# A change to a kernel

A Trainium2 kernel in Tile. Each change is traced through the code before it is run; then its result is given, and at the end why.

## The inputs

From the reference program:

~~~python
D_MODEL = 1024
BATCH = 1
SEQ = 512
DEPTH = 2
N_META = 16
CHUNK = 64
PAD = CHUNK - N_META
D_FF = 2816
EPS = 1e-6
N_MIXERS = 2
N_RET = (DEPTH + 1) // 2
N_GLA = DEPTH // 2
RET_HEADS = 4
RET_DK = D_MODEL // RET_HEADS
RET_DV = 2 * D_MODEL // RET_HEADS
RET_IN = 2 * D_MODEL + 4 * D_MODEL
ROPE_BASE = 10000.0
GLA_HEADS = 4
GLA_DK = D_MODEL // 2 // GLA_HEADS
GLA_DV = D_MODEL // GLA_HEADS
GLA_RANK = 16
GLA_TAU = 16.0
GLA_HK = GLA_HEADS * GLA_DK
GLA_HV = GLA_HEADS * GLA_DV
GLA_IN = 2 * GLA_HK + 2 * GLA_HV + GLA_RANK
kernel_name = "hybrid_retnet_gla_macaron_meta"
_drawn_inputs = setup_inputs
def setup_inputs(seed: int = 0) -> dict:
    key = jax.random.key(seed)
    ks = jax.random.split(key, 20)
    nrm = lambda k, shape, fan_in: jax.random.normal(k, shape, jnp.float32) * (fan_in ** -0.5)
    gain = lambda k, shape: 1.0 + 0.01 * jax.random.normal(k, shape, jnp.float32)
    return {
        "x": jax.random.normal(ks[0], (BATCH, SEQ, D_MODEL), jnp.float32),
        "meta_tokens": jax.random.normal(ks[1], (N_META, D_MODEL), jnp.float32),
        "norm_ffn1": gain(ks[2], (DEPTH, D_MODEL)),
        "ffn1_w_in": nrm(ks[3], (DEPTH, D_MODEL, 2 * D_FF), D_MODEL),
        "ffn1_w_out": nrm(ks[4], (DEPTH, D_FF, D_MODEL), D_FF),
        "norm_mix": gain(ks[5], (DEPTH, D_MODEL)),
        "norm_ffn2": gain(ks[6], (DEPTH, D_MODEL)),
        "ffn2_w_in": nrm(ks[7], (DEPTH, D_MODEL, 2 * D_FF), D_MODEL),
        "ffn2_w_out": nrm(ks[8], (DEPTH, D_FF, D_MODEL), D_FF),
        "ret_w_in": nrm(ks[9], (N_RET, D_MODEL, RET_IN), D_MODEL),
        "ret_head_norm": gain(ks[10], (N_RET, RET_HEADS, RET_DV)),
        "ret_w_out": nrm(ks[11], (N_RET, RET_HEADS * RET_DV, D_MODEL), RET_HEADS * RET_DV),
        "gla_w_in": nrm(ks[12], (N_GLA, D_MODEL, GLA_IN), D_MODEL),
        "gla_w_gate": nrm(ks[13], (N_GLA, GLA_RANK, GLA_HK), GLA_RANK),
        "gla_b_gate": 0.1 * jax.random.normal(ks[14], (N_GLA, GLA_HK), jnp.float32),
        "gla_head_norm": gain(ks[15], (N_GLA, GLA_HEADS, GLA_DV)),
        "gla_w_out": nrm(ks[16], (N_GLA, GLA_HV, D_MODEL), GLA_HV),
        "final_norm": gain(ks[17], (D_MODEL,)),
    }
def setup_inputs(seed=0):
    import zlib
    import numpy as np
    out = dict(_drawn_inputs(seed))
    spreads = {}
    factors = {'norm_ffn1': 6.463,
     'norm_mix': 3.266,
     'norm_ffn2': 26.076,
     'ret_head_norm': 31.301,
     'gla_b_gate': 3.061,
     'gla_head_norm': 64.0,
     'final_norm': 32.907}
    for name, (base, spread) in spreads.items():
        noise = np.random.default_rng([zlib.crc32(name.encode()), seed]).standard_normal(out[name].shape)
        drawn = base * np.exp(spread * noise) if base else spread * noise
        out[name] = __import__('jax').numpy.asarray(drawn.astype(out[name].dtype))
    for name, factor in factors.items():
        out[name] = (out[name] * factor).astype(out[name].dtype)
    return out
~~~

## The kernel

This version passes the check below. Parts that the changes do not touch are left out, as marked.

~~~python
import collections
from contextlib import ExitStack
import numpy as np
import concourse.bass as bass
import concourse.tile as tile
from concourse import mybir
from concourse._compat import with_exitstack
F32 = mybir.dt.float32
F32R = mybir.dt.float32r
I32 = mybir.dt.int32
AF = mybir.ActivationFunctionType
ALU = mybir.AluOpType
P = 128
HP = P // 2
D = 1024
KD = D // P
NM = 16
T = 528
EPS = 1e-6
NF = 22
GROUPS = ((0, 4), (4, 6), (6, 10), (10, 14), (14, 18), (18, 22))
HALVES = ((0, 264), (264, 528))
GHALVES = ((0, 272), (272, 528))
XHALVES = ((16, 272), (272, 528))
# ... lines 25 to 27 left out
PO = (0, 528, 928, 1200, 1344, 1360)
RB = 4
BY_JT = ((0, 128, 4, 512), (512, 16, 1, 16))
BY_P = ((16, 128, 4, 512), (0, 128, 1, 16))
CW = 1024
PW = 512
AHEAD = 5
HEAD_START = 300
G_F1, G_MIX, G_F2, G_FIN, G_RH, G_GH, G_BG = 0, 16, 32, 48, 56, 72, 80
NG = 84
class Weights:
    UNIT = ("a11", "s2", "s1", "s3", "a12", "s4", "a22")
    FIRST = ("s2", "s1", "a11", "s3", "a12", "s4", "a22")
    def __init__(self, tc, ctx, raw_bufs=4, bufs=7):
        self.nc = tc.nc
        self.raw_pool = ctx.enter_context(tc.tile_pool(name="wraw", bufs=raw_bufs))
        self.pool = ctx.enter_context(tc.tile_pool(name="wsplit", bufs=bufs))
        self.raw_bufs, self.bufs = raw_bufs, bufs
        self.chunks, self.raw = [], {}
        self.plan, self.parts, self.sums = [], {}, {}
        self.loaded = self.done = self.split = self.taken = 0
        self.live = set()
        self.sum_pool = None
    def add(self, key, ap):
# ... lines 52 to 66 left out
            t = self.raw_pool.tile([P, CW], F32, tag="raw", name=f"raw{self.loaded}")
# ... lines 68 to 71 left out
        V = self.nc.vector
# ... lines 73 to 85 left out
    def _split(self, upto):
        oldest = min(self.live, default=self.taken)
        upto = min(upto, len(self.plan), oldest + self.bufs)
        while self.split < upto:
# ... lines 90 to 93 left out
            hi = self.pool.tile([P, PW], F32R, tag="hi", name=f"whi{i}")
            lo = self.pool.tile([P, PW], F32R, tag="lo", name=f"wlo{i}")
# ... lines 96 to 103 left out
    def prime(self, n=None):
        bufs = self.raw_bufs
# ... lines 106 to 108 left out
    def get(self, key):
        i = self.taken
        assert self.plan[i][0] == key, (self.plan[i][0], key)
        n = 1
        while len(key) == len(self.plan[i][0]) and i + n < len(self.plan) and self.plan[i + n][0] == key:
            n += 1
        self.taken += n
        self.live.update(range(i, i + n))
        self._split(i + n)
        return [(j,) + self.parts.pop(j) for j in range(i, i + n)]
    @staticmethod
    def at(w, c):
        _, hi, lo = w[c // PW]
# ... lines 122 to 125 left out
    def free(self, w):
        self.live.difference_update(j for j, _, _ in w)
@with_exitstack
def trunk(ctx, tc, a):
    nc = tc.nc
    V, S, G = nc.vector, nc.scalar, nc.gpsimd
    const = ctx.enter_context(tc.tile_pool(name="const", bufs=1))
    resid = ctx.enter_context(tc.tile_pool(name="resid", bufs=1))
    upool = ctx.enter_context(tc.tile_pool(name="upool", bufs=1))
    tmp = ctx.enter_context(tc.tile_pool(name="tmp", bufs=2))
    acc = ctx.enter_context(tc.tile_pool(name="acc", bufs=2, space=bass.MemoryType.PSUM))
    W = Weights(tc, ctx)
    def plan_ffn(w_in, w_out, layer, which):
# ... lines 139 to 142 left out
        for gi, (f0, f1) in enumerate(GROUPS):
# ... lines 144 to 150 left out
            for f in range(f0, f1, 2):
                for s, o in (("g", 0), ("u", NF)):
                    mine, ds = ds[:per], ds[per:]
# ... lines 154 to 158 left out
    def plan_ro(h):
        for dp in range(4):
            W.add(("ro", h, dp), a["ret_o"][h, dp])
    def plan_ret():
        for h in range(RH):
            for j in (2 * h, 2 * h + 1):
                W.add(("rqk", j), a["ret_in"][j])
            for j in (8 + 2 * h, 8 + 2 * h + 1):
                W.add(("rqk", j), a["ret_in"][j])
            if h:
                plan_ro(h - 1)
# ... lines 170 to 181 stand in the diff
        for p in range(2):
            for h in (2 * p, 2 * p + 1):
                W.add(("gq", h), a["gla_in"][h])
                if h == 0:
                    W.add(("gw",), a["gla_gate"])
                W.add(("gk", h), a["gla_in"][4 + h])
            for h in (2 * p, 2 * p + 1):
                for m in range(2):
                    W.add(("gv", h, m), a["gla_in"][8 + 2 * h + m])
# ... lines 191 to 208 left out
    gains = const.tile([P, NG], F32, name="gains")
# ... lines 210 to 212 left out
    for d in range(1, KD):
        nc.sync.dma_start(xa[:, d:d + 1, :], xT[:, d:d + 1, :])
    W.prime()
    ident = const.tile([P, P], F32, name="ident")
    nc.sync.dma_start(ident, a["tri"][0])
    causal = const.tile([P, P], F32, name="causal")
    nc.sync.dma_start(causal, a["tri"][1])
    ones = const.tile([P, P], F32, name="ones")
# ... lines 221 to 228 stand in the diff
        return tc.high_priority(offset=HEAD_START)
    count = [0]
    pend = collections.deque()
    def later(n, fn):
        pend.append([n, fn])
    def hook():
        W.fetch()
        if pend:
            pend[0][0] -= 1
            if pend[0][0] <= 0:
                pend.popleft()[1]()
    def drain_pending():
        while pend:
            pend.popleft()[1]()
    def mm3(ps, lh, ll, rh, rl, start, stop, **kw):
        nc.tensor.matmul(ps, lhsT=lh, rhs=rh, start=start, stop=False, **kw)
        nc.tensor.matmul(ps, lhsT=lh, rhs=rl, start=False, stop=False, **kw)
        nc.tensor.matmul(ps, lhsT=ll, rhs=rh, start=False, stop=stop, **kw)
    other = {}
    def psum_pool(banks):
        count[0] += 1
        other["banks"], other["turn"] = banks, 0
        return tc.tile_pool(name=f"psum{count[0]}", bufs=1, space=bass.MemoryType.PSUM)
    def acc_tile(name):
        other["turn"] += 1
        if other["banks"] == 2 and other["turn"] % 3 == 0:
            return other["pool"].tile([P, 2, 512], F32, tag="acc", name=name)
        return acc.tile([P, 2, 512], F32, tag="acc", name=name)
    def bank(name):
        return other["pool"].tile([P, 512], F32, tag="bank", name=name, bufs=other["banks"])
    def proj(ps_out, w, off, nk, xh, xl, rng):
        for k in range(nk):
            mm3(ps_out, *W.at(w, off + k * P),
                xh[k][:, rng[0]:rng[1]], xl[k][:, rng[0]:rng[1]], k == 0, k == nk - 1)
    def split(hi, lo, src):
        S.copy(hi, src)
        V.tensor_sub(lo, src, hi.bitcast(F32))
    def rsqrt_rows(sq, parts, width, name, finish):
# ... lines 267 to 278 left out
        dg = tmp.tile([P, T], F32, tag="hf", name=f"dg_{name}")
        V.tensor_tensor(dg[:w, :n].rearrange("p (j t) -> p j t", j=nj),
                        ident[:w, :w].unsqueeze(1).broadcast_to([w, nj, w]),
                        r[:w, :nj].unsqueeze(2).broadcast_to([w, nj, w]), ALU.mult)
        def spread(q):
            bc = bank(f"bc_{name}{q}")
            nc.tensor.matmul(bc[:, :np_], lhsT=ones[:w, :], rhs=dg[:w, q * np_:(q + 1) * np_], start=True, stop=True)
            finish(bc, q)
        return [lambda q=q: spread(q) for q in range(parts)]
    def enter(gcol, by, lag=1):
        count[0] += 1
# ... lines 290 to 299 stand in the diff
            else:
                t = tmp.tile([P, T], F32, tag="sg", name=f"sq_{name}_{d}")
                S.activation(t[:, t0:], x[d][:, t0:], AF.Square)
                V.tensor_add(sq[:, t0:], sq[:, t0:], t[:, t0:])
            if d == KD - 1:
                def st():
# ... lines 306 to 318 stand in the diff
            cols = []
            for b0, w, nb, _ in by:
                for j in range(nb):
                    nc.tensor.matmul(st[:w, col + j:col + j + 1], lhsT=sq[:, b0 + j * w:b0 + (j + 1) * w],
                                     rhs=ones[:, 0:1], start=first, stop=b0 == by[-1][0] and j == nb - 1,
                                     skip_group_check=True)
                    first = False
                cols.append(col)
                col += nb
            dg = tmp.tile([P, T], F32, tag="hf", name=f"dg_{name}")
# ... lines 329 to 343 left out
        feed.scaled, feed.squared, feed.gcol = scaled, squared, gcol
        return feed
    def split_scaled(hi, lo, src, by_row):
        S.activation(hi, src, AF.Copy, scale=by_row)
        V.scalar_tensor_tensor(lo, src, by_row, hi.bitcast(F32), ALU.mult, ALU.subtract)
    def pair(t, halves):
        return t[:, halves[0][0]:halves[1][1]].rearrange("p (b t) -> p b t", b=2)
    def width(halves):
        return halves[0][1] - halves[0][0]
# ... lines 353 to 364 stand in the diff
        su = pool.tile([P, 4, 264], F32, tag="su", name=f"su{name}")
        s1, s5, u2, u3 = (su[:, i, :wd] for i in range(4))
        started = set()
        def quarter(q, into, what):
            w = W.get(key + (q,))
# ... lines 370 to 376 stand in the diff
                    rh, rl = uh[kk][:, r0:r1], ul[kk][:, r0:r1]
                mm3(ps[into], *W.at(w, k * P), rh, rl, k == 0 and into not in started, k == 3, skip_group_check=True)
            started.add(into)
            W.free(w)
            hook()
        for q in (W.FIRST if first else W.UNIT)[:3]:
            quarter(q, *{"a11": ("X", "b11"), "s2": ("Y", "t2"), "s1": ("Z", "t1")}[q])
            with urgent():
                if q == "a11":
                    S.copy(s1, ps["X"])
                elif q == "s1":
                    S.copy(s5, ps["Z"])
                if q == ("a11" if first else "s2"):
                    V.tensor_add(u2, ps["Y"], s1)
        mid()
        quarter("s3", "Y", "t3")
        with urgent():
            V.tensor_add(u3, ps["Y"], s1)
        quarter("a12", "X", "b21")
        with urgent():
            done(0, 0, None, ps["X"])
        quarter("s4", "Z", "b22")
        with urgent():
            done(0, 1, ps["Z"], u2)
            done(1, 1, u3, s5)
        quarter("a22", "Y", "t4")
        with urgent():
            done(1, 0, ps["Y"], s1)
    def ffn(which, layer, halves, gcol, feed, late=False):
# ... lines 406 to 433 stand in the diff
                    for o, view in outs["g"]:
                        V.tensor_mul(view(sg), o, view(rb))
                    S.activation(sg[:, a0:], sg[:, a0:], AF.Silu)
                    for o, view in outs["u"]:
# ... lines 438 to 444 stand in the diff
                hh, hl = [], []
                for f in range(f0, f1 if gi == 0 else f0):
                    ps, outs = {}, {}
                    for s in "gu":
                        w = W.get((which, layer, s, f))
                        if (2 * f + (s == "u")) % 3 < 2:
                            t = acc_tile(f"p{me}{s}{f}")
                            ps[s] = [t[:, hf, :wd] for hf in range(2)]
                            outs[s] = [(t[:, :, :wd], lambda t: pair(t, halves))]
                        else:
                            ps[s] = [bank(f"p{me}{s}{f}{hf}")[:, :wd] for hf in range(2)]
                            outs[s] = [(ps[s][hf], lambda t, hf=hf: t[:, halves[hf][0]:halves[hf][1]])
                                       for hf in range(2)]
                        for hf, (r0, r1) in enumerate(halves):
                            proj(ps[s][hf], w, 0, KD, uh, ul, (r0, r1))
# ... lines 460 to 465 stand in the diff
                    if f:
# ... lines 467 to 475 stand in the diff
                for f in range(f0, f0 if gi == 0 else f1, 2):
                    sg, up = [], []
                    for s in "gu":
                        res = [tiles(s, f + i) for i in range(2)]
                        mine, todo = todo[:per], todo[per:]
                        def done(i, hf, a_, b_):
# ... lines 482 to 511 left out
    def out_steps(name, key, hh, hl, halves, scale, feed, per=1, part=None):
        nk, wd = len(hh), width(halves)
        ws, ps = {}, {}
        def products(d, k0, k1):
# ... lines 516 to 519 left out
            for hf, (r0, r1) in enumerate(halves):
                for k in range(k0, k1):
                    mm3(ps[d][:, hf, :wd], *W.at(ws[d // per], ((d % per) * nk + k) * P),
                        hh[k][:, r0:r1], hl[k][:, r0:r1], k == 0, k == nk - 1)
                if k1 == nk:
                    if hf == 1 and d % per == per - 1:
                        W.free(ws[d // per])
                    hook()
        def step(d):
            if part and d == 0:
                for i in range(2):
                    products(i, 0, part)
# ... lines 532 to 540 stand in the diff
            st()
# ... lines 542 to 548 stand in the diff
            r0, r1 = halves[hf]
            V.scalar_tensor_tensor(x[d][:, r0:r1], ps[d][hf], scale, x[d][:, r0:r1], ALU.mult, ALU.add)
            if d == 0:
                S.activation(sqa[hf][:, :wd], x[0][:, r0:r1], AF.Square)
            else:
                t = tmp.tile([P, T], F32, tag="hf", name=f"sqf{hf}_{d}")
                S.activation(t[:, :wd], x[d][:, r0:r1], AF.Square)
                if (d, hf) == (KD - 1, 1):
                    return t
# ... lines 558 to 569 stand in the diff
                                           ALU.mult, ALU.mult)
                nc.sync.dma_start(out_a[:, 2 * q:2 * q + 2, :], y.rearrange("p (b t) -> p b t", b=2))
        for d in range(KD):
            ws[d] = W.get(key(d))
            if d < KD - tail:
                t = acc_tile(f"pl_{d}")
                ps[d] = [t[:, hf, :wd] for hf in range(2)]
            else:
                ps[d] = [bank(f"pl_{d}")[:, :wd]]
# ... lines 579 to 588 left out
        for d in range(KD - tail, KD):
            ps[d].append((bank(f"pl2_{d}") if d % 2 else acc_tile(f"pl2_{d}")[:, 0, :])[:, :wd])
            r0, r1 = halves[1]
# ... lines 592 to 596 left out
        drain_pending()
        drain_pending()
# ... lines 599 to 609 left out
        for d in range(KD - 2, KD):
            turn(d)
        ms = tmp.tile([P, 8], F32, tag="ms", name="ms_fb")
        V.tensor_scalar(ms[:, :2], st[:, :2], 1.0 / D, EPS, ALU.mult, ALU.add)
        r = tmp.tile([P, 8], F32, tag="r", name="r_fb")
        G.tensor_tensor(r[:, :2], ms[:, :2], half_neg[:, :2], ALU.pow)
# ... lines 616 to 622 stand in the diff
                    V.tensor_scalar(ys, yt[j][:, b, :], r[:, j:j + 1], None, ALU.mult)
                nc.sync.dma_start(a["out_b"][j * P:(j + 1) * P, b * 512:(b + 1) * 512], ys)
    def retention(feed):
        with tc.tile_pool(name="retp", bufs=1) as rp, tc.tile_pool(name="rets", bufs=3) as sp, psum_pool(RB) as pp:
            other["pool"] = pp
# ... lines 628 to 635 stand in the diff
                    tabs[s] = rp.tile([P, 2, T], F32, tag="ph" if s == "q" else "pl", name=f"rope{s}{h}")
                    queue.dma_start(tabs[s], a["rope"][h, i])
            def norm(k):
                if k % 4 == 0:
# ... lines 640 to 651 stand in the diff
                    return [t[:, hf, :wd] for hf in range(2)], [(t[:, :, :wd], lambda o: pair(o, HALVES))]
                ps = [bank(f"{name}{hf}")[:, :wd] for hf in range(2)]
                return ps, [(ps[hf], lambda o, r=r: o[:, r[0]:r[1]]) for hf, r in enumerate(HALVES)]
            def out(h, fd=None, part=None):
                out_proj(f"r{h}", lambda dp: ("ro", h, dp), og[h][0], og[h][1], HALVES, 1.0, fd, per=2, part=part)
            def head(h):
                qk = {}
                def rope(s):
                    outs = []
                    for m in range(2):
                        w = W.get(("rqk", (0 if s == "q" else 8) + 2 * h + m))
                        ps, views = halves_of(f"p{s}{h}{m}", "qk".index(s) * 2 + m)
                        outs.append(views)
                        for hf, r in enumerate(HALVES):
                            proj(ps[hf], w, 0, KD, uh, ul, r)
# ... lines 667 to 676 stand in the diff
                        pa = tmp.tile([P, T], F32, tag="sg", name=f"ra{s}{h}{m}")
                        pb = tmp.tile([P, T], F32, tag="hf", name=f"rb{s}{h}{m}")
                        for t, views, c in ((pa, outs[0], ca), (pb, outs[1], cb)):
                            for o, view in views:
                                V.tensor_mul(view(t), o, view(tab[:, c, :]))
                        V.tensor_tensor(pa, pa, pb, op)
                        qk[s, m] = [rp.tile([P, T], F32R, tag=f"{s}{i}{m}", name=f"{s}{i}{m}_{h}") for i in range(2)]
                        split(qk[s, m][0], qk[s, m][1], pa)
                vt, sgs, v, sc_parts = [], [], [], []
                def values():
                    if h == 0:
                        for m in range(4):
                            w = W.get(("rv", h, m))
                            ps, views = halves_of(f"pv{h}{m}", m)
                            vt.append(rp.tile([P, T], F32, tag=f"gs{m}", name=f"vt{h}{m}"))
                            for hf, r in enumerate(HALVES):
                                proj(ps[hf], w, 0, KD, uh, ul, r)
                                if hf == 1:
                                    W.free(w)
                                hook()
                                if m == 3:
# ... lines 698 to 705 stand in the diff
                        def done(i, hf, p_, q_, m0=m0):
                            o = vt[m0 + i][:, HALVES[hf][0]:HALVES[hf][1]]
                            if p_ is None:
                                S.copy(o, q_)
                            else:
                                V.tensor_add(o, p_, q_)
                        unit(("rv", h, m0), f"rv{h}{m0}", False, HALVES, th, tl, rp, lambda: None, done)
                def turn(j):
# ... lines 714 to 716 left out
                    tv = bank(f"tv{h}{j}")
# ... lines 718 to 743 left out
                def gates(m0, mid, use):
                    mine = [rp.tile([P, T], F32, tag=f"gs{m0 + i}", name=f"gs{h}{m0 + i}") for i in range(2)]
                    def done(i, hf, p_, q_):
                        r0, r1 = HALVES[hf]
                        o = mine[i][:, r0:r1]
                        if p_ is None:
                            S.activation(o, q_, AF.Silu)
                        else:
# ... lines 752 to 758 stand in the diff
                    for m in range(4):
                        po = acc_tile(f"po{h}{m}")
                        for j in range(NJ):
                            j0, jw = j * P, JW[j]
                            for hf, (r0, r1) in enumerate(((0, P), (P, T))):
                                i0 = max(r0, j0)
                                if i0 >= r1:
# ... lines 766 to 779 left out
                def stats(sqs, fin, lag=1):
                    for q, spread in enumerate(rsqrt_rows(sqs, 2, RDV, f"ro{h}", lambda bc, q: fin(bc, *HALVES[q]))):
                        later(1 if q else lag, spread)
                def gain(m):
                    return gains[:, G_RH + 4 * h + m:G_RH + 4 * h + m + 1]
                def result():
                    og[h] = [rp.tile([P, 4, T], F32R, tag="v" + i, name=f"og{i}{h}") for i in "hl"]
# ... lines 787 to 798 stand in the diff
                        steps()
                    gates(0, (lambda: None) if h else steps, lambda *_: None)
                    gates(2, lambda: None, lambda *_: None)
                    def into(m, o, r):
                        V.scalar_tensor_tensor(sgs[m][:, r[0]:r[1]], o, gain(m), sgs[m][:, r[0]:r[1]],
                                               ALU.mult, ALU.mult)
# ... lines 805 to 808 left out
                            t = tmp.tile([P, T], F32, tag="hf", name=f"og{h}{m}{q0}")[:, :q1 - q0]
# ... lines 810 to 833 left out
    def gla(feed):
        with tc.tile_pool(name="glap", bufs=1) as gp, psum_pool(2) as pp:
# ... lines 836 to 854 left out
            Q, K, Km = {}, {}, {}
# ... lines 856 to 872 left out
            pairs = [{}, {}]
            FIRST = (0, 768, 512, 1152)
            def qk_done(t, ps):
                kind, h = t[0], t[1] if len(t) > 1 else 0
                if kind == "gz":
                    drain_pending()
                    z = tmp.tile([P, T], F32, tag="hf", name="gz")
                    for q, (q0, q1) in enumerate(GHALVES):
                        V.tensor_mul(z[:, q0:q1], ps[:, q, :q1 - q0], rb[:, q0:q1])
                    split(zh, zl, z)
                    return
                p, j = h // 2, h % 2
                pr = pairs[p]
                if "Q" not in pr:
                    pr["Q"] = gp.tile([P, 2, 512], F32, tag="Q", name=f"Q{p}")
                    pr["K"] = gp.tile([P, 2, 512], F32, tag="K", name=f"K{p}")
                    pr["Km"] = gp.tile([P, 2, P], F32, tag="Km", name=f"Km{p}")
                    V.memset(pr["Km"], 0.0)
                if kind == "gq":
                    V.scalar_tensor_tensor(pr["Q"][:, j, :].rearrange("p (b t) -> p b t", b=2), banks(ps),
                                           float(P) ** -0.5, pair(rb, XHALVES), ALU.mult, ALU.mult)
                else:
                    V.tensor_mul(pr["K"][:, j, :].rearrange("p (b t) -> p b t", b=2), banks(ps), pair(rb, XHALVES))
                    V.tensor_mul(pr["Km"][:, j, :NM], ps[:, 0, :NM], rb[:, :NM])
            def levels(p, filler):
                pr = pairs[p]
                Qt, Kt, Km_ = pr["Q"], pr["K"], pr["Km"]
                Pd = gp.tile([P, 2, 512], F32, tag="Pd", name=f"Pd{p}")
# ... lines 901 to 918 left out
                def advance(s, tot, keys=True):
                    nb = 512 // (2 * s)
                    new = gp.tile([P, 2, nb], F32, tag=f"tot{s}", name=f"tot{p}_{s}") if keys else None
                    for j in range(2):
                        tv = tot[:, j, :].rearrange("p (n two) -> p n two", two=2)
# ... lines 924 to 932 left out
                s, lv = 1, 0
                while s <= 64:
# ... lines 935 to 941 left out
                    s, lv = 2 * s, lv + 1
# ... lines 943 to 965 left out
                for s in (1, 2, 4, 8):
                    nb = NM // (2 * s)
                    for j in range(2):
                        kb = kmv[:, j, :].rearrange("p (n two s) -> p n two s", two=2, s=s)
                        tb = mt[:, j, :].rearrange("p (n two) -> p n two", two=2)
                        V.tensor_tensor(kb[:, :, 0, :], kb[:, :, 0, :], tb[:, :, 1:2].broadcast_to([P, nb, s]), ALU.mult)
                    if s < 8:
                        new = gp.tile([P, 2, nb], F32, tag=f"mt{s}", name=f"mt{p}_{s}")
                        for j in range(2):
                            tb = mt[:, j, :].rearrange("p (n two) -> p n two", two=2)
                            V.tensor_tensor(new[:, j, :], tb[:, :, 0], tb[:, :, 1], ALU.mult)
                        mt = new
                filler()
                ps = acc_tile(f"lv{p}_m")
                for j in range(2):
                    nc.tensor.matmul(ps[:, j, :], lhsT=Km_[:, j, :], rhs=Qt[:, j, :], start=True, stop=True)
                for J in range(4):
                    o = FIRST[J]
                    split(PF[0][:, :, o:o + P], PF[1][:, :, o:o + P], Pd[:, :, J * P:(J + 1) * P])
                PM = [gp.tile([P, 2, 512], F32R, tag="QK"[i], name=f"PM{i}{p}") for i in range(2)]
                split(PM[0], PM[1], ps)
                pr.update(PF=PF, PM=PM)
            def values(p):
                pr = pairs[p]
                pr["v"] = [gp.tile([P, 5, 512], F32R, tag=f"v{i}", name=f"v{i}{p}") for i in range(2)]
                steps = []
                vt = {}
                hold = {}
                for j in range(2):
                    for m in range(2):
                        for hf in range(2):
                            def step(j=j, m=m, hf=hf):
                                if hf == 0:
                                    hold["w"] = W.get(("gv", 2 * p + j, m))
                                    hold["ps"] = acc_tile(f"gv{p}{j}{m}")
                                proj(hold["ps"][:, hf, :264], hold["w"], 0, KD, uh, ul, HALVES[hf])
                                if hf == 1:
                                    W.free(hold["w"])
                                hook()
                                if hf == 1:
                                    if not vt:
                                        tv = gp.tile([P, 4, T], F32, tag="PF0", name=f"vt{p}")
                                        vt.update({(q // 2, q % 2): tv[:, q, :] for q in range(4)})
                                    S.copy(pair(vt[j, m], HALVES), hold["ps"][:, :, :264])
                            steps.append(step)
                def turn(jt):
                    t0, c = (0, 4) if jt == 0 else (NM + (jt - 1) * P, jt - 1)
                    tv = bank(f"tv{p}{jt}")
                    for j in range(2):
                        for m in range(2):
                            nc.tensor.transpose(tv[:, (2 * j + m) * P:(2 * j + m + 1) * P], vt[j, m][:, t0:t0 + P], ident)
                    split_scaled(pr["v"][0][:, jt, :], pr["v"][1][:, jt, :], tv, rc[:, c:c + 1])
                steps.append(lambda: [turn(jt) for jt in range(5)])
                return steps
            def gate_steps(p):
                pr = pairs[p]
                pr["sg"] = {}
                steps = []
                for j in range(2):
                    for m in range(2):
                        def step(j=j, m=m):
                            w = W.get(("gg", 2 * p + j, m))
                            pg = acc_tile(f"gg{p}{j}{m}")
# ... lines 1029 to 1037 left out
                        steps.append(step)
                return steps
            def pv(p, j):
                pr = pairs[p]
                h = 2 * p + j
                po = acc_tile(f"go{h}")
                vh, vl = pr["v"]
                for m in range(2):
                    c = slice(j * 256 + m * P, j * 256 + (m + 1) * P)
                    todo = [(1 + J, pr["PF"], slice(FIRST[J], FIRST[J] + 512 - J * P), slice(J * P, 512))
                            for J in range(4)]
                    todo.append((0, pr["PM"], slice(0, 512), slice(0, 512)))
                    for n, (jt, Pt, src, dst) in enumerate(todo):
                        mm3(po[:, m, dst], vh[:, jt, c], vl[:, jt, c], Pt[0][:, j, src], Pt[1][:, j, src],
                            n == 0, n == len(todo) - 1)
                ob = gp.tile([P, 2, 512], F32, tag="Pd", name=f"gob{h}")
                V.tensor_copy(ob, po)
                s2 = tmp.tile([P, T], F32, tag="sg", name=f"gs2{h}")
                s1 = tmp.tile([P, T], F32, tag="sqa", name=f"gs1{h}", bufs=1)
                S.activation(s1[:, :512], ob[:, 0, :], AF.Square)
                S.activation(s2[:, :512], ob[:, 1, :], AF.Square)
                V.tensor_add(s1[:, :512], s1[:, :512], s2[:, :512])
                def fin(bc, _):
                    for m in range(2):
                        gc = gains[:, G_GH + 2 * h + m:G_GH + 2 * h + m + 1]
                        t = tmp.tile([P, 528], F32, tag="hf", name=f"gt{h}{m}")
# ... lines 1064 to 1082 left out
            def out_step(dp):
                og = pairs[0]["og"]
                w = W.get(("go", 0, dp))
                for dd in range(2):
# ... lines 1087 to 1097 left out
                    xv = x[d][:, NM:].rearrange("p (b t) -> p b t", b=2)
# ... lines 1099 to 1129 left out
            hh = [og[j, m][0] for j in range(2) for m in range(2)]
            hl = [og[j, m][1] for j in range(2) for m in range(2)]
            out_proj("g1", lambda dp: ("go", 1, dp), hh, hl, XHALVES, 1.0, feed, per=2)
    feed = enter(G_F1, BY_P, 4)
# ... lines 1134 to 1145 left out
def _constants():
    f32 = np.float32
    half = 128
# ... lines 1149 to 1209 left out
~~~

## The check

Each version is built for the chip and then run in the instruction-level simulator with its race detector on. The run must end, and the outputs must be finite and agree with the reference within bounds. A version can fail by a data race, a semaphore race, a deadlock, NaN or inf, wrong values, a read of memory that it has not written, or a refusal by the build. The simulator fills memory that was never written with NaN and refuses most reads of bytes that still belong to an earlier tile. Tile gives a tile its slot at its first write; tiles of one tag take their slots in the order in which the code first writes them, while other ready work may be reordered; a deadlock over slots is found when the kernel is built. The race detector takes semaphore waits and drains, with what follows from them, as order. Queue order serves between TensorE's matmuls and transposes, except in the row-tile case below; on another engine it does not order a compute instruction's write after an earlier compute instruction's read, whatever the distance. It also counts as data races, when nothing orders them, two engines on one PSUM bank and 32-partition quadrant, reads included; two matmuls from different row tiles of one tiling mode into one bank and quadrant; and two Pool instructions in which different Q7 cores both read or both write the same 16 partitions, the cores being counted from each operand's start partition. A wait on an engine's compute instruction covers its earlier compute instructions. Most reads of SBUF or PSUM bytes last written under another tensor's name are refused, padding included.

## Change 1, to the kernel above

~~~diff
--- before.py
+++ after.py
@@ -170,12 +170,12 @@
             for s, o in (("rv", 16), ("rg", 32)):
                 for m in range(0, 4, 2):
                     c = o + 4 * h + m
-                    if h == 0 and s == "rv":
+                    if h == 0 and (s, m) != ("rg", 2):
                         W.add((s, h, m), a["ret_in"][c])
                         W.add((s, h, m + 1), a["ret_in"][c + 1])
                     else:
                         W.add_unit((s, h, m), a["ret_in"][c], a["ret_in"][c + 1],
-                                   W.FIRST if h == 0 and m == 0 else W.UNIT)
+                                   W.UNIT)
         plan_ro(RH - 1)
     def plan_gla():
         W.add(("gz",), a["gla_in"][24])
@@ -221,8 +221,9 @@
     V.memset(ones, 1.0)
     half_neg = const.tile([P, 8], F32, name="half_neg")
     V.memset(half_neg, -0.5)
-    uh = [upool.tile([P, T], F32R, tag=f"uh{d}", name=f"uh{d}") for d in range(KD)]
-    ul = [upool.tile([P, T], F32R, tag=f"ul{d}", name=f"ul{d}") for d in range(KD)]
+    uha = upool.tile([P, KD, T], F32R, tag="uh", name="uha")
+    ula = upool.tile([P, KD, T], F32R, tag="ul", name="ula")
+    uh, ul = [[t[:, d, :] for d in range(KD)] for t in (uha, ula)]
     rb = upool.tile([P, T], F32, tag="rb", name="rb")
     rc = upool.tile([P, 8], F32, tag="rc", name="rc")
     def urgent():
@@ -290,10 +291,14 @@
         name = f"n{count[0]}"
         t0 = min(b[0] for b in by)
         sq = tmp.tile([P, T], F32, tag="sqa", name=f"sqa_{name}", bufs=1)
-        def scaled(d):
+        def scaled(d, parts="hl"):
             g = gains[:, gcol + d:gcol + d + 1]
+            hi, lo, src = uh[d][:, t0:], ul[d][:, t0:], x[d][:, t0:]
             with urgent():
-                split_scaled(uh[d][:, t0:], ul[d][:, t0:], x[d][:, t0:], g)
+                if "h" in parts:
+                    S.activation(hi, src, AF.Copy, scale=g)
+                if "l" in parts:
+                    V.scalar_tensor_tensor(lo, src, g, hi.bitcast(F32), ALU.mult, ALU.subtract)
         def squared(d):
             if d == 0:
                 S.activation(sq[:, t0:], x[0][:, t0:], AF.Square)
@@ -306,13 +311,16 @@
                     with urgent():
                         stats()
                 later(lag, st)
-        def feed(d):
-            scaled(d)
+        def feed(d, ins):
+            scaled(d, "hl" if d < KD - 2 else "h")
             if d >= 2:
                 squared(d - 2)
             if d == KD - 1:
-                squared(d - 1)
-                squared(d)
+                with tc.issue_after(ins.ins):
+                    scaled(d - 1, "l")
+                    scaled(d, "l")
+                    squared(d - 1)
+                    squared(d)
         def stats():
             st = bank(f"st_{name}")
             col, first = 0, True
@@ -353,12 +361,16 @@
     def t_sums(pool, name, th, tl, halves, k, u1, u2):
         (a0, a1), (b0, b1) = halves
         wd = a1 - a0
-        t = pool.tile([P, 4, 264], F32, tag="su", name=f"tt{name}{k}")
-        V.tensor_sub(t[:, 0, :wd], u1[:, b0:b1], u1[:, a0:a1])
-        V.tensor_sub(t[:, 1, :wd], u2[:, b0:b1], t[:, 0, :wd])
-        V.tensor_sub(t[:, 2, :wd], u2[:, b0:b1], u1[:, b0:b1])
-        V.tensor_sub(t[:, 3, :wd], u2[:, a0:a1], t[:, 1, :wd])
-        split(th[k][:, :, :wd], tl[k][:, :, :wd], t[:, :, :wd])
+        n = u1.shape[1]
+        t = pool.tile([P, 4, n, 264], F32, tag="su", name=f"tt{name}{k}")[:, :, :, :wd]
+        V.tensor_sub(t[:, 0], u1[:, :, b0:b1], u1[:, :, a0:a1])
+        V.tensor_sub(t[:, 1], u2[:, :, b0:b1], t[:, 0])
+        V.tensor_sub(t[:, 2], u2[:, :, b0:b1], u1[:, :, b0:b1])
+        V.tensor_sub(t[:, 3], u2[:, :, a0:a1], t[:, 1])
+        hi, lo = [o[k // 2][:, :, k % 2:k % 2 + n, :wd] for o in (th, tl)]
+        for j in range(0, 4, 4 // n):
+            c = slice(j, j + 4 // n)
+            split(hi[:, c], lo[:, c], t[:, c])
     def unit(key, name, first, halves, th, tl, pool, mid, done):
         wd = width(halves)
         ps = {b: bank(f"{b}{name}")[:, :wd] for b in "XYZ"}
@@ -370,7 +382,7 @@
             for k in range(4):
                 if what[0] == "t":
                     i = int(what[1]) - 1
-                    rh, rl = th[k][:, i, :wd], tl[k][:, i, :wd]
+                    rh, rl = [t[k // 2][:, i, k % 2, :wd] for t in (th, tl)]
                 else:
                     kk = k + 4 * (int(what[1]) - 1)
                     r0, r1 = halves[int(what[2]) - 1]
@@ -406,28 +418,34 @@
         me = f"{which}{layer}"
         (a0, a1), (b0, b1) = halves
         wd = a1 - a0
-        with tc.tile_pool(name=f"h_{me}", bufs=10) as hp, tc.tile_pool(name=f"t_{me}", bufs=1) as tp, \
+        with tc.tile_pool(name=f"h_{me}", bufs=5) as hp, tc.tile_pool(name=f"t_{me}", bufs=1) as tp, \
                 tc.tile_pool(name=f"s_{me}", bufs=4) as sp, psum_pool(4) as pp:
             W.sum_pool = sp
             other["pool"] = pp
-            th = [tp.tile([P, 4, 264], F32R, tag=f"th{k}", name=f"th{me}{k}") for k in range(4)]
-            tl = [tp.tile([P, 4, 264], F32R, tag=f"tl{k}", name=f"tl{me}{k}") for k in range(4)]
+            th = [tp.tile([P, 4, 2, 264], F32R, tag=f"th{k}", name=f"th{me}{k}") for k in range(2)]
+            tl = [tp.tile([P, 4, 2, 264], F32R, tag=f"tl{k}", name=f"tl{me}{k}") for k in range(2)]
+            pairs = {}
+            def half(tag, name, i, dt):
+                if i % 2 == 0:
+                    pairs[tag] = hp.tile([P, 2, T], dt, tag=tag, name=name)
+                return pairs[tag][:, i % 2, :]
             def hidden(f, hh, hl, up):
-                hh.append(hp.tile([P, T], F32R, tag="hh", name=f"hh{me}{f}"))
-                hl.append(hp.tile([P, T], F32R, tag="hl", name=f"hl{me}{f}"))
+                hh.append(half("hh", f"hh{me}{f}", f, F32R))
+                hl.append(half("hl", f"hl{me}{f}", f, F32R))
                 split(hh[-1][:, a0:], hl[-1][:, a0:], up[:, a0:])
             def tiles(s, f):
                 return tmp.tile([P, T], F32, tag={"g": "sg", "u": "hf"}[s], name=f"{s}{me}{f}")
-            normed = [None] * KD
+            normed = {}
             def norm(k):
-                normed[k] = hp.tile([P, T], F32, tag=("hh", "hl")[k // 4], name=f"un{me}{k}")
-                V.scalar_tensor_tensor(normed[k][:, a0:], x[k][:, a0:], gains[:, gcol + k:gcol + k + 1], rb[:, a0:],
-                                       ALU.mult, ALU.mult)
-                return normed[k]
+                t = normed[k] = hp.tile([P, 2, T], F32, tag=("hh", "hl")[k // 4], name=f"un{me}{k}")
+                for i in range(2):
+                    V.scalar_tensor_tensor(t[:, i, a0:], x[k + i][:, a0:], gains[:, gcol + k + i:gcol + k + i + 1],
+                                           rb[:, a0:], ALU.mult, ALU.mult)
+                return t
             def sums(k):
                 t_sums(tp, me, th, tl, halves, k, norm(k), norm(k + 4))
             def renorm(k, r0, r1):
-                split(uh[k][:, r0:r1], ul[k][:, r0:r1], normed[k][:, r0:r1])
+                split(uha[:, k:k + 2, r0:r1], ula[:, k:k + 2, r0:r1], normed[k][:, :, r0:r1])
             def evac(f, outs):
                 sg, up = tiles("g", f), tiles("u", f)
                 with urgent():
@@ -438,7 +456,7 @@
                         V.tensor_mul(view(up), o, view(rb))
                 V.tensor_mul(up[:, a0:], up[:, a0:], sg[:, a0:])
                 hidden(f, hh, hl, up)
-                for k in ((0,), (1, 2), (3,), ())[f]:
+                for k in (((0,), (2,), (), ()) if late else ((2,), (), (), ()))[f]:
                     sums(k)
             prev = None
             for gi, (f0, f1) in enumerate(GROUPS):
@@ -460,6 +478,9 @@
                             if hf == 1:
                                 W.free(w)
                             hook()
+                        if (s, f) == ("g", 0) and not late:
+                            drain_pending()
+                            sums(0)
                         if (s, f) == (("g", 1) if late else ("u", 0)):
                             drain_pending()
                             evac(0, first if late else outs)
@@ -467,9 +488,9 @@
                         evac(f, outs)
                     first = outs
                 if gi == 0:
-                    for k in range(KD):
+                    for k in range(0, KD, 2):
                         renorm(k, a0, a1)
-                    for k in range(4, KD):
+                    for k in range(4, KD, 2):
                         renorm(k, b0, b1)
                 todo = prev or []
                 per = KD // (f1 - f0)
@@ -532,9 +553,9 @@
             products(d, part if part and d < 2 else 0, nk)
             xv = pair(x[d], halves)
             with urgent():
-                V.scalar_tensor_tensor(xv, ps[d][:, :, :wd], scale, xv, ALU.mult, ALU.add)
+                ins = V.scalar_tensor_tensor(xv, ps[d][:, :, :wd], scale, xv, ALU.mult, ALU.add)
             if feed:
-                feed(d)
+                feed(d, ins)
         return [lambda d=d: step(d) for d in range(KD)]
     def out_proj(*args, **kw):
         for st in out_steps(*args, **kw):
@@ -542,7 +563,8 @@
     def out_last(key, hh, hl, halves, scale):
         nk, wd = len(hh), width(halves)
         tail = 6
-        sqa = [upool.tile([P, T], F32, tag=f"ul{hf}", name=f"sqf{hf}") for hf in range(2)]
+        xga, tail_ = [upool.tile([P, KD, T], F32, tag=f"u{i}", name=f"end{i}") for i in "hl"]
+        sqa = [tail_[:, hf, :] for hf in range(2)]
         ws, ps, xg = {}, {}, {}
         out_a = a["out"].rearrange("(d p) t -> p d t", p=P)
         def evac(d, hf):
@@ -558,12 +580,12 @@
                 V.tensor_add(sqa[hf][:, :wd], sqa[hf][:, :wd], t[:, :wd])
         def gained(d):
             r0, r1 = halves[1]
-            xg[d] = upool.tile([P, wd], F32, tag=f"uh{d}", name=f"xg{d}")
+            xg[d] = xga[:, d, :wd]
             S.activation(xg[d], x[d][:, r0:r1], AF.Copy, scale=gains[:, G_FIN + d:G_FIN + d + 1])
         def first_half(bc, _):
             r0, r1 = halves[0]
             for q in range(4):
-                y = upool.tile([P, T], F32, tag=f"ul{2 + q}", name=f"y{q}")[:, :2 * wd]
+                y = tail_[:, 2 + q, :2 * wd]
                 for i in range(2):
                     d = 2 * q + i
                     V.scalar_tensor_tensor(y[:, i * wd:(i + 1) * wd], x[d][:, r0:r1], gains[:, G_FIN + d:G_FIN + d + 1], bc[:, :wd],
@@ -616,7 +638,7 @@
         for b in range(2):
             for j in range(2):
                 ys = (tmp.tile([P, T], F32, tag="hf", name=f"yb{j}{b}") if j else
-                      upool.tile([P, T], F32, tag=f"ul{6 + b}", name=f"yb{j}{b}"))[:, :512]
+                      tail_[:, 6 + b, :])[:, :512]
                 if j == 0:
                     S.activation(ys, yt[j][:, b, :], AF.Copy, scale=r[:, j:j + 1])
                 else:
@@ -628,8 +650,8 @@
             W.sum_pool = sp
             (a0, a1), (b0, b1) = HALVES
             wd = a1 - a0
-            th = [rp.tile([P, 4, 264], F32R, tag=f"th{k}", name=f"rth{k}") for k in range(4)]
-            tl = [rp.tile([P, 4, 264], F32R, tag=f"tl{k}", name=f"rtl{k}") for k in range(4)]
+            th = [rp.tile([P, 4, 2, 264], F32R, tag=f"th{k}", name=f"rth{k}") for k in range(2)]
+            tl = [rp.tile([P, 4, 2, 264], F32R, tag=f"tl{k}", name=f"rtl{k}") for k in range(2)]
             og, normed, tabs = {}, [None] * KD, {}
             def tables(h, queue):
                 for i, s in enumerate("qk"):
@@ -640,12 +662,12 @@
                     normed[k] = rp.tile([P, 4, T], F32, tag="v" + "hl"[k // 4], name=f"run{k}")
                 u = normed[k - k % 4][:, k % 4, :]
                 V.scalar_tensor_tensor(u, x[k], gains[:, G_MIX + k:G_MIX + k + 1], rb, ALU.mult, ALU.mult)
-                return u
+                return u.unsqueeze(1)
             def sums(k):
                 t_sums(rp, "r", th, tl, HALVES, k, norm(k), norm(k + 4))
             def renorm(r0, r1):
-                for k in range(KD):
-                    split(uh[k][:, r0:r1], ul[k][:, r0:r1], normed[k - k % 4][:, k % 4, r0:r1])
+                for k in range(0, KD, 4):
+                    split(uha[:, k:k + 4, r0:r1], ula[:, k:k + 4, r0:r1], normed[k][:, :, r0:r1])
             def halves_of(name, i):
                 if i % 4 < 2:
                     t = acc_tile(name)
@@ -667,10 +689,11 @@
                             if hf == 1:
                                 W.free(w)
                             hook()
+                        if (h, s, m) == (0, "q", 0):
+                            drain_pending()
+                            sums(0)
                     tab = tabs[s]
                     if h == 0:
-                        if s == "q":
-                            drain_pending()
                         for c in range(2):
                             V.tensor_mul(tab[:, c, :], tab[:, c, :], rb)
                     for m, (ca, cb, op) in enumerate(((0, 1, ALU.subtract), (1, 0, ALU.add))):
@@ -698,8 +721,8 @@
                                     renorm(*r)
                             for o, view in views:
                                 S.copy(view(vt[m]), o)
-                            if m < 2:
-                                sums(m + 2)
+                            if m == 0 and True:
+                                sums(3)
                         return
                     for m0 in (0, 2):
                         vt.extend(rp.tile([P, T], F32, tag=f"gs{m0 + i}", name=f"vt{h}{m0 + i}") for i in range(2))
@@ -752,7 +775,20 @@
                             V.tensor_add(o, p_, q_)
                             S.activation(o, o, AF.Silu)
                         use(m0 + i, r0, r1, o)
-                    unit(("rg", h, m0), f"rg{h}{m0}", h == 0 and m0 == 0, HALVES, th, tl, rp, mid, done)
+                    if h == 0 and m0 == 0:
+                        for i in range(2):
+                            w = W.get(("rg", h, i))
+                            ps, views = halves_of(f"pg{h}{i}", 2)
+                            for hf, r in enumerate(HALVES):
+                                proj(ps[hf], w, 0, KD, uh, ul, r)
+                                if hf == 1:
+                                    W.free(w)
+                                hook()
+                            for o, view in views:
+                                S.activation(view(mine[i]), o, AF.Silu)
+                            mid() if i else None
+                    else:
+                        unit(("rg", h, m0), f"rg{h}{m0}", False, HALVES, th, tl, rp, mid, done)
                     sgs.extend(mine)
                 def pv(into):
                     sqs = tmp.tile([P, T], F32, tag="sqa", name=f"osq{h}", bufs=1)
@@ -787,12 +823,12 @@
                     og[h] = [[t[:, m, :] for m in range(4)] for t in og[h]]
                 rope("q")
                 if h == 0:
-                    sums(0)
+                    sums(1)
                 rope("k")
                 if h:
                     out(h - 1)
-                else:
-                    sums(1)
+                if h == 0 and True:
+                    sums(2)
                 values()
                 if h < RH - 1:
                     if h:
~~~

### Trace

1. The hunks, in order.
 - `plan_ret`: for h = 0 the keys ("rg",0,0) and ("rg",0,1) become plain chunks; every remaining unit takes `W.UNIT`.
 - `uh`/`ul`: sixteen tiles become `uha` and `ula`, [P, 8, 528], tags "uh" and "ul".
 - `scaled`/`feed`: hi and lo parts are separated; `feed` takes `ins` and wraps the last parts in `tc.issue_after`.
 - `t_sums`/`unit`: `th`, `tl` become two tiles [P, 4, 2, 264]; tag "su" may hold [P, 4, n, 264].
 - `ffn`: hidden and normed tiles come in pairs, `bufs=5`; `sums` and `renorm` work on pairs, and `sums(0)` moves to after ("g", 0) when not late.
 - `out_steps` hands `ins` to `feed`; `out_last` puts its scratch into `xga` and `tail_` on tags "uh" and "ul".
 - `retention`: new `th`/`tl` shapes, `renorm` four rows at a time, `sums` and the drain moved, and `gates(0)` of head 0 as two plain projections on PSUM tag "bank".

2. Weight order. For h = 0 the test `(s, m) != ("rg", 2)` is true for rv 0, rv 2 and rg 0, so the plan holds ("rv",0,0..3), ("rg",0,0), ("rg",0,1), then the seven ("rg",0,2,q). The gets in `values` ask for ("rv", 0, m); `gates(0)` asks for `("rg", h, i)`, i = 0, 1; `gates(2)` calls `unit` with first False, so it walks `W.UNIT`. The assert in `W.get` holds. Each new projection frees `w` at hf == 1.

3. `uha` and `ula`. `uh[d]` is now the view `t[:, d, :]`, and all uses that are printed slice it further. In `out_last`, `xga` and `tail_` take the same slots under bufs=1. Could that wait for something later? The readers of `uha` precede the last output products in the code, so no cycle forms. `tail_` rows 0 and 1 hold the squares, 2 to 5 hold `y`, and 6 and 7 hold `yb`. Row d of `xga` is written by `gained(d)`. No overlap appears.

4. `feed`. At d = 6 only hi is written; at d = 7 hi of 7, then lo of 6 and 7. All of it precedes the next projection in the code. The edge of `issue_after` runs from later Vector instructions to the earlier residual add, so it adds no cycle. The caller printed passes `ins`; other possible callers lie in left-out lines.

5. `t_sums` in `ffn`. `sums(0)` takes norm(0) and norm(4), n = 2, and fills `th[0][:, :, 0:2]`; `sums(2)` fills `th[1]`. `unit` reads `t[k // 2][:, i, k % 2, :wd]`: k = 3 gives th[1] row 1, which holds original index 3. The splits carry three free dimensions, 2 x 2 x wd. In retention n = 1, and `k % 2:k % 2 + 1` lands on the same places; `sums` is called for 0, 1, 2 and 3, each once. `rb` exists first, since `drain_pending()` precedes each `sums(0)` that was moved.

6. Slots of "hh" in `ffn`. Group 0 writes two normed pairs and two hidden pairs, group 1 one hidden pair: five. Group 2 takes two more after `renorm` has released the normed pairs, and group 0's products are spent in group 1. `renorm` uses keys 0, 2, 4 and 6, all made by sums(0) and sums(2). This closes.

7. `renorm` in retention uses `normed[0]` and `normed[4]`, [P, 4, T] each. Their rows are all written by `sums(3)`, which now comes at m = 0 in `values`, before m = 3. So `uh` is normalized before `gates(0)`, and Silu of the plain product needs no `rb`. The arithmetic of the new gate is right.

8. The slots of the new gate. In `values`, head 0 writes `vt.append(rp.tile([P, T], F32, tag=f"gs{m}", name=f"vt{h}{m}"))` for m = 0..3. In `gates(0)`, `mine` is `rp.tile([P, T], F32, tag=f"gs{m0 + i}", ...)`, so `mine[0]` and `mine[1]` use gs0 and gs1. The pool is `name="retp", bufs=1`. Therefore `mine[0]` gets its slot only after the last reader of vt[0].
 When is vt read? All of head 0's branch in `values` is printed, and it ends in `return` without calling `turn`. For h = 0 the plain `steps()` call is skipped, and `gates(0, (lambda: None) if h else steps, ...)` hands `steps` over as `mid`. The bodies of `turn` and `steps` are partly left out, but nothing printed between `values` and `mid` reads the finished vt, and the value rows have to be turned from it. That reading therefore comes in `mid` or later.

9. Where does `mid` stand now? The old `unit` called `mid()` after three quarters and before every `done`, hence before the first write of `mine`. The new loop is, for i = 0: project, then `S.activation(view(mine[i]), o, AF.Silu)`, with no `mid`; for i = 1: project, the same activation, then `mid() if i else None`. Both mine[0] and mine[1] are thus first written ahead of the transposes that read vt[0] and vt[1].

10. Could the scheduler simply bring the transposes forward, since they need no `mine`? Follow the PSUM slots. `halves_of(f"pg{h}{i}", 2)` has 2 % 4 = 2, so it takes two banks per i. With i = 0 and 1 that is four tiles of tag "bank", and `psum_pool(RB)` gives RB = 4. `turn` begins with `tv = bank(f"tv{h}{j}")`, the fifth tile in order.
 - Trip i = 0: two banks are filled; their evacuation writes mine[0] and waits for slot gs0.
 - Trip i = 1: the other two banks are filled; their evacuation writes mine[1] and waits for gs1.
 - `mid`: the first `tv` needs a bank, so it waits for an evacuation.
 The evacuation waits for the release of vt[0], which waits for the transpose into `tv`. Tiles of one tag are first written in code order, so `tv` cannot overtake the pg tiles. The circle closes on every schedule.

11. Might another pool serve `tv`? `bank` always takes `other["pool"]` with `bufs=other["banks"]`, four here. The spare accumulators belong to `acc_tile`, another tag. No way out appears.

12. Weighing. Steps 2 to 7 close. The fault is the slot cycle of steps 8 to 10: Silu into gs0, the reader of vt[0], a free bank, Silu again. It does not depend on timing, and it is met while slots are assigned, before any value is computed. The one reservation is the left-out bodies of `turn` and `steps`; that nothing printed between `values` and `mid` reads the finished vt makes the reading of vt there nearly certain. The forecast is a deadlock found by the build.

Verdict before the run: it deadlocks (chance of passing: 5 in 100).

### Result

The version deadlocked.

~~~text
DeadlockException: Deadlock detected!
Tile gs00_5451 (needed by I-5515, InstActivation from kernel.py::788) is waiting for a slot of tag 'gs0' of pool 'retp' (bufs=1); all of that tag's slots are held by vt00_5187.
Tile gs01_5452 (needed by I-5577, InstActivation from kernel.py::788) is waiting for a slot of tag 'gs1' of pool 'retp' (bufs=1); all of that tag's slots are held by vt01_5257.
Tile whi217_5732 (needed by I-5734, InstTensorCopy from kernel.py::96) is waiting for a slot of tag 'hi' of pool 'wsplit' (bufs=7); all of that tag's slots are held by whi210_5413, whi211_5483, whi212_5487, whi213_5545, whi214_5549, whi215_5694, whi216_5713.
Tile tv00_5599 (needed by I-5600, InstMatmult from kernel.py::742) is waiting for a slot of tag 'bank' of pool 'psum5' (bufs=4); all of that tag's slots are held by pg000_5453, pg001_5454, pg010_5517, pg011_5518.
Tile ropeq1_5914 (needed by I-5915, InstDMACopy from kernel.py::659) is waiting for a slot of tag 'ph' of pool 'retp' (bufs=1); all of that tag's slots are held by ph0_5579.
Tile ropek1_5916 (needed by I-5917, InstDMACopy from kernel.py::659) is waiting for a slot of tag 'pl' of pool 'retp' (bufs=1); all of that tag's slots are held by pl0_5580.
Tile raw108_5753 (needed by I-5754, InstDMACopy from kernel.py::68) is waiting for a slot of tag 'raw' of pool 'wraw' (bufs=4); all of that tag's slots are held by raw104_5348, raw105_5411, raw106_5698, raw107_5717.
If the tiles on a line above must be live at the same time, raise bufs= for their tag or give some of them another tag.
  line 1241, in kernel: with tile.TileContext(nc) as tc:
~~~

## Trying a fix

Steps 8 to 10 found it: gs00 and gs01 wait for vt00 and vt01, while tv00 waits for bank, all four held by pg000 to pg011. Both Silu writes must follow `mid()`, and `mid()` must come while banks are free: after trip 0's projection, with two held.

~~~diff
--- before.py
+++ after.py
@@ -785,7 +785,8 @@
                                     W.free(w)
                                 hook()
+                            if i == 0:
+                                mid()
                             for o, view in views:
                                 S.activation(view(mine[i]), o, AF.Silu)
-                            mid() if i else None
                     else:
                         unit(("rg", h, m0), f"rg{h}{m0}", False, HALVES, th, tl, rp, mid, done)
~~~

The transposes now precede both writes of `mine`, so gs0 and gs1 can be released. Only pg00's two banks are held across `mid()`; the old `unit` held X, Y and Z there and left one bank. No weight is taken in a different order. The left-out body of `steps` and an order, race or value fault elsewhere in this wide change, hidden by the deadlock, remain the risk. Chance of passing: 83 in 100.

The patched version passed the check.

The run bears out the cycle: with `mid()` ahead of both Silu writes the version builds and passes; it was not run on a chip. The patch cures the fault for the check. It gives up letting the second gate's projection fill its banks ahead of the transposes, and keeps the plain projections. A call before the loop, with no gate bank held, would likely serve too. That both Silu writes must follow `mid()` asks more than the slots do: the cycle also needs all four banks held, and with a bank free for `tv` the transposes may be ordered ahead of a waiting Silu; no run shown tried that order. No run tested the other hunks alone.

## Why change 1 failed

The rule that decides the case comes from `bufs` in the code and from first writes of one tag in code order: a tile may take a held slot only if the holder's last reader can run without it.

Before the change `unit` protected these lines. It called `mid()` after three quarters, with banks X, Y and Z held and one free, and before any `done` wrote `mine`. The waits on "hi", "raw", "ph" and "pl" are likely followers.

On a chip. The build stops while the instructions are being ordered, so no program exists and nothing reaches a chip.

The trace in hindsight. Steps 8 to 10 decided it, and they hold. Steps 8 and 10 rested on the left-out bodies of `turn` and `steps`; the holders and waiters in the message agree with that reading, and so does the pass of the patched version, whose patch moves only the call of `mid()`. Step 4 left other callers of `feed` open; the patched version was built and run, so no call of `feed` that was traced lacked `ins`.

To carry over. When a unit that calls a middle step before writing its results is replaced by plain projections, check whether those results reuse a slot whose holder is last read in that middle step, and count the PSUM banks held when it starts.
